# A change to a kernel

A Trainium2 kernel in raw Bass. Each change is traced through the code before it is run; then its result is given, and at the end why.

## The inputs

From the reference program:

~~~python
D_MODEL = 2048
BATCH = 1
SEQ = 512
DEPTH = 2
DEC_BATCH = 1
DEC_SEQ = 64
PAST_LEN = 512
CHUNK = 64
Q_BLOCK = 128
N_A_LAYERS = DEPTH // 2
N_B_LAYERS = DEPTH - N_A_LAYERS
FOX_HEADS = 16
FOX_HEAD_DIM = D_MODEL // FOX_HEADS
FOX_WIDTH = FOX_HEADS * FOX_HEAD_DIM
FOX_IN = 4 * FOX_WIDTH + FOX_HEADS
FOX_FORGET_BIAS = 3.0
MLA_HEADS = 16
Q_LORA_RANK = 512
KV_LORA_RANK = 512
QK_NOPE_DIM = 128
QK_ROPE_DIM = 64
V_HEAD_DIM = 128
MLA_WIDTH = MLA_HEADS * V_HEAD_DIM
MLA_IN = Q_LORA_RANK + MLA_WIDTH
MLA_SCALE = (QK_NOPE_DIM + QK_ROPE_DIM) ** -0.5
FOX_SCALE = FOX_HEAD_DIM ** -0.5
ROPE_THETA = 10000.0
NORM_EPS = 1e-6
NEG_INF = -1e30
kernel_name = 'yoco_fox_mla_streaming_encoder'
~~~

The reference program's inputs, by name, type and shape:

~~~text
x_prompt: float32 [1, 512, 2048]
x_sample: float32 [1, 64, 2048]
cache_fox_k: float32 [1, 1, 512, 16, 128]
cache_fox_v: float32 [1, 1, 512, 16, 128]
cache_fox_logf: float32 [1, 1, 512, 16]
cache_mla_ckv: float32 [1, 512, 512]
cache_mla_krope: float32 [1, 512, 64]
fox_norm_g: float32 [1, 2048]
fox_w_in: float32 [1, 2048, 8208]
fox_b_f: float32 [1, 16]
fox_q_norm_g: float32 [1, 128]
fox_k_norm_g: float32 [1, 128]
fox_w_out: float32 [1, 2048, 2048]
kv_norm_g: float32 [2048]
mla_w_dkv: float32 [2048, 576]
mla_ckv_norm_g: float32 [512]
mla_krope_norm_g: float32 [64]
mla_w_ukv: float32 [512, 16, 256]
mla_knope_norm_g: float32 [128]
mla_norm_g: float32 [1, 2048]
mla_w_in: float32 [1, 2048, 2560]
mla_qa_norm_g: float32 [1, 512]
mla_w_uq: float32 [1, 512, 16, 192]
mla_qnope_norm_g: float32 [1, 128]
mla_qrope_norm_g: float32 [1, 64]
mla_w_out: float32 [1, 2048, 2048]
~~~

## The kernel

This version passes the check below. Parts that the changes do not touch are left out, as marked.

~~~python
from contextlib import ExitStack
import numpy as np
import concourse.bass as bass
from concourse import mybir
F32 = mybir.dt.float32
F32R = mybir.dt.float32r
BF16 = mybir.dt.bfloat16
ALU = mybir.AluOpType
ACT = mybir.ActivationFunctionType
AX = mybir.AxisListType
P = 128
D_MODEL, SEQ, NEW, PAST = 2048, 512, 64, 512
HEADS, HD = 16, 128
LAT, ROPE = 512, 64
# ... lines 15 to 23 left out
SM = NT
KT = D_MODEL // P
LT = LAT // P
UK = 2
RAW_FOX = 2
TIME = SEQ + PAST + NEW
SAMP = PAST + NEW
BR = HD + ROPE
class Sig:
    def __init__(self, sem, per=1, unit=1, credit=0, ahead=0):
        self.sem, self.per, self.unit, self.credit, self.ahead = sem, per, unit, credit, ahead
# ... lines 35 to 44 left out
        return eng.matmul(out, x, ident, start=True, stop=True)
    return eng.transpose(out, x, ident)
def steps(eng, n, body):
    body(0, n == 1)
    if n > 2:
        with eng.Fori(1, n - 1) as i:
            body(i, False)
    if n > 1:
        body(n - 1, True)
class Core:
    def __init__(self, nc, ctx, dram):
        self.nc, self.ctx, self.dram = nc, ctx, dram
        self.base = (nc.sbuf_base + 63) // 64 * 64
        self.limit = nc.sbuf_usable_end
        self.X = self.base
        self.Y = self.X + 73728
        self.W = self.Y + 40960
        self.bank = [ctx.enter_context(nc.psum_tensor(f"bank{b}", [P, 512], F32)) for b in range(8)]
        self.used = []
# ... lines 64 to 75 left out
    def sem(self, name, per=1, unit=1, credit=0, ahead=0):
# ... lines 77 to 88 left out
class Gemm:
    def __init__(self, c, tag, src, steps_, units, kk, n, raw, act, gain, place, slots=2, wplace=None):
        self.slots = slots
        self.c, self.src, self.steps, self.units, self.kk, self.n, self.raws = c, src, steps_, units, kk, n, raw
        self.hi, self.lo, self.smp = act
        self.gain = gain
        assert units % raw == 0 or raw >= units * steps_
        self.raw = [place(f"{tag}_raw{i}", [P, kk, n]) for i in range(raw)]
        place = wplace or place
        self.whi = [place(f"{tag}_whi{i}", [P, kk, n], F32R) for i in range(slots)]
        self.wlo = [place(f"{tag}_wlo{i}", [P, kk, n], F32R) for i in range(slots)]
        self.arrived = [c.sem(f"{tag}_arrived{i}", units // raw, 16) for i in range(raw)]
        self.w_hi = c.sem(f"{tag}_w_hi", units)
        self.w_lo = c.sem(f"{tag}_w_lo", units)
        self.used = c.sem(f"{tag}_used", units)
        self.done = c.sem(f"{tag}_done", NT)
    def load(self, eng, h, u):
        self.w_lo.wait(eng, h, u - self.raws + 1)
        eng.dma_start(self.raw[u % self.raws][:], self.src[h, u]).then_inc(self.arrived[u % self.raws].sem, 16)
# ... lines 108 to 110 left out
        raw, hi = self.raw[u % self.raws], self.whi[u % self.slots]
# ... lines 112 to 120 left out
        raw, hi, lo = self.raw[u % self.raws], self.whi[u % self.slots], self.wlo[u % self.slots]
# ... lines 122 to 130 left out
    def multiply(self, eng, h, u, t):
        out = self.c.bank[t][:, 0:self.n]
        whi, wlo = self.whi[u % self.slots], self.wlo[u % self.slots]
        first, last = u == 0, u == self.units - 1
        for k in range(self.kk):
# ... lines 136 to 141 left out
            for i, (a, w) in enumerate(pairs):
                op = eng.matmul(out, a, w[:, k, :], start=(first and k == 0 and i == 0),
                                stop=(last and k == self.kk - 1 and i == len(pairs) - 1))
        if t == SM:
            op.then_inc(self.used.sem, 1)
        elif last:
            op.then_inc(self.done.sem, 1)
# ... lines 149 to 156 stand in the diff
        self.hi_out = c.sem(f"{tag}_hi_out")
        self.lo_out = c.sem(f"{tag}_lo_out")
    def jobs(self):
        out, last = [], {}
        for k in range(self.kt):
            out.append((self.banks[k % len(self.banks)], [k], False))
# ... lines 163 to 168 stand in the diff
        return full
    def views(self, b, ks, s):
# ... lines 171 to 173 left out
        src = self.c.bank[b][:, 0:4 * NEW].rearrange("p (k t) -> p k t", k=4)
        return src, self.smp[:, ks[0]:ks[0] + 4, 0:NEW], self.smp[:, ks[0]:ks[0] + 4, NEW:2 * NEW]
    def pe(self, eng, part=slice(None)):
        for i, b, ks, s, prev in self.jobs()[part]:
            if prev is not None:
                eng.wait_ge(self.lo_out.sem, prev + 1)
            for j, k in enumerate(ks):
                if s:
                    op = eng.transpose(self.c.bank[b][:, j * NEW:(j + 1) * NEW],
                                       self.src[0:NEW, SM, k * P:(k + 1) * P], self.ident[0:NEW, 0:NEW])
                else:
                    for t in range(NT):
                        op = eng.transpose(self.c.bank[b][:, t * P:(t + 1) * P],
                                           self.src[:, t, k * P:(k + 1) * P], self.ident[:, :])
            op.then_inc(self.turned.sem, 1)
    def act(self, eng, part=slice(None)):
        for i, b, ks, s, _ in self.jobs()[part]:
            src, hi, lo = self.views(b, ks, s)
            eng.wait_ge(self.turned.sem, i + 1)
            eng.activation(hi, src, ACT.Copy).then_inc(self.hi_out.sem, 1)
    def dve(self, eng, part=slice(None)):
        for i, b, ks, s, _ in self.jobs()[part]:
            src, hi, lo = self.views(b, ks, s)
            eng.wait_ge(self.hi_out.sem, i + 1)
            eng.tensor_tensor(lo, src, hi.bitcast(F32), ALU.subtract).then_inc(self.lo_out.sem, 1)
class Front:
# ... lines 200 to 202 left out
    def __init__(self, c, K, H, free_at):
        self.c, self.K = c, K
# ... lines 205 to 227 left out
        self.ss_mm, self.ss_out, self.root, self.rows = s("a_ss_mm"), s("a_ss_out"), s("a_root"), s("a_rows")
        self.row_mm, self.scaled = s("a_row_mm"), s("a_scaled")
        self.soft, self.logs, self.scan, self.f_neg, self.out = (s(f"a_{n}") for n in ("soft", "logs", "scan", "f_neg", "out"))
    def sp_start(self, sp, G):
        K, d = self.K, self.c.dram
# ... lines 233 to 239 left out
        sp.dma_start(K.ident[:], d["ident"]).then_inc(self.consts.sem, 16)
        for dst, name in K.loads:
            sp.dma_start(dst[:], d[name]).then_inc(self.consts.sem, 16)
        sp.dma_start(self.lf[:, SEQ:SEQ + PAST], d["cache_logf"]).then_inc(self.consts.sem, 16)
# ... lines 244 to 248 left out
    def sp_logf(self, sp):
        sp.dma_start(self.c.dram["out_logf"][:, 0:SEQ], self.lf[:, 0:SEQ]).then_inc(self.out.sem, 16)
        sp.dma_start(self.c.dram["out_logf"][:, SEQ:], self.lf[:, SEQ + PAST:]).then_inc(self.out.sem, 16)
    def pool(self, pool):
# ... lines 253 to 259 left out
        pool.tensor_tensor(self.K.rstd0[:], self.ss[:], self.half[:], ALU.pow).then_inc(self.root.sem, 1)
# ... lines 261 to 285 left out
    def dve_x(self, dve, u):
# ... lines 287 to 289 left out
        dve.tensor_tensor(self.smp[:, k, NEW:2 * NEW], self.xt[u][:, :, SEQ:], self.smp[:, k, 0:NEW].bitcast(F32),
                          ALU.subtract).then_inc(self.x_lo.sem, 1)
# ... lines 292 to 301 left out
    def dve_forget_weights(self, dve):
# ... lines 303 to 306 left out
        dve.tensor_tensor(self.wfs[:, :, 32:48], self.wf[:], self.wfs[:, :, 0:HEADS].bitcast(F32),
                          ALU.subtract).then_inc(self.wf_lo.sem, 1)
# ... lines 309 to 314 left out
    def dve_rows(self, dve):
        dve.wait_ge(self.root.sem, 1)
# ... lines 317 to 338 left out
    def dve_scan(self, dve):
        z, e, lf, F, one = self.z, self.e, self.lf, self.F, self.one
        dve.wait_ge(self.soft.sem, 2)
        dve.scalar_tensor_tensor(lf[:, 0:SEQ], z[:, 0:SEQ], 0.0, e[:, 0:SEQ], ALU.min, ALU.subtract).then_inc(self.logs.sem, 1)
        dve.scalar_tensor_tensor(lf[:, SEQ + PAST:], z[:, SEQ:], 0.0, e[:, SEQ:], ALU.min, ALU.subtract).then_inc(self.logs.sem, 1)
# ... lines 344 to 372 left out
        I = self.K.ident
# ... lines 374 to 380 left out
class Consts:
    def __init__(self, c):
# ... lines 383 to 385 left out
        self.ident = place("ident", [P, P])
# ... lines 387 to 401 left out
class FoxHead:
# ... lines 403 to 407 left out
    def __init__(self, c, K, place):
        self.c, self.K = c, K
        self.jobs = {n: (s, i) for i, (n, s) in enumerate(zip(self.NAMES, self.SLOTS))}
        self.slots = {False: dict(zip(self.NAMES, self.SLOTS)), True: dict(zip(self.NAMES, self.LAST))}
        self.raw = place("b_raw", [P, TT, 4, HD])
# ... lines 413 to 502 left out
    def act_split(self, eng, g, name):
        if name == "cache_k":
            self.ck_in.wait(eng, g, 1)
            eng.activation(self.nkhi[:, 0:PAST], self.ck[:], ACT.Copy).then_inc(self.hi_done.sem, 1)
            return
        self.wait_ready(eng, g, name)
        for src, hi, lo in self.split_views(name):
            op = eng.activation(hi, src, ACT.Copy)
        op.then_inc(self.hi_done.sem, 1)
    def dve_split(self, eng, g, name):
        self.hi_done.wait(eng, g, self.SPLITS.index(name) + 1)
        if name == "cache_k":
            eng.tensor_tensor(self.nklo[:, 0:PAST], self.ck[:], self.nkhi[:, 0:PAST].bitcast(F32),
                              ALU.subtract).then_inc(self.ck_lo.sem, 1)
            return
        for src, hi, lo in self.split_views(name):
# ... lines 519 to 532 left out
        raw = self.raw[0:NEW, SM, :, :].rearrange("p s d -> p (s d)")
# ... lines 534 to 573 left out
    def act_new_out_lo(self, eng, g):
        self.wait_ready(eng, g, "on")
        src = self.bank("on")[NEW:2 * NEW, 0:256].rearrange("p (a d) -> p a d", a=2)
        eng.activation(self.on_lo[:], src, ACT.Copy).then_inc(self.on_moved.sem, 1)
# ... lines 578 to 580 left out
    def dve_sums(self, eng, g):
        self.sq.wait(eng, g, 1)
        for n, t in ((P, slice(0, NT)), (NEW, slice(SM, TT))):
            op = eng.tensor_reduce(self.ss[0:n, 2 * t.start:2 * t.stop], self.qk2[0:n, t, :, :].rearrange("p t s d -> p (t s) d"),
                                   AX.X, ALU.add)
        op.then_inc(self.sums.sem, 1)
        self.sums.wait(eng, g, 1)
        eng.tensor_scalar(self.ss[:], self.ss[:], 1.0 / HD, EPS, ALU.mult, ALU.add).then_inc(self.var.sem, 1)
# ... lines 589 to 633 left out
    def dve_scale_gate(self, eng, g):
        self.wait_out_of(eng, g, "sb")
# ... lines 636 to 648 left out
    def dve_new_out(self, eng, g):
        self.on_moved.wait(eng, g, 1)
        src = self.bank("on")[0:NEW, 0:256].rearrange("p (a d) -> p a d", a=2)
# ... lines 652 to 656 left out
    def pe_job(self, eng, g, name):
        K, b = self.K, self.bank(name)
# ... lines 659 to 663 left out
        elif name in ("q", "k"):
            for t in range(NT):
                op = eng.transpose(b[:, t * P:(t + 1) * P], self.raw[:, t, "qk".index(name), :], K.ident[:, :])
        elif name in ("s0", "s1", "s2", "s3"):
# ... lines 668 to 674 left out
        elif name in ("sa", "sb"):
# ... lines 676 to 681 left out
        elif name == "pn":
            self.wait_out_of(eng, g, "sb")
# ... lines 684 to 714 left out
def block_b(c, K, proj):
# ... lines 716 to 718 left out
    G = Gemm(c, "b", d["w_fox"], HEADS, KT // UK, UK, 512, RAW_FOX, act, K.g_fox, place)
    H = FoxHead(c, K, place)
    A = Front(c, K, H, place.cur[0])
    o_all = K.o_fox
    U, R = G.units, G.raws
    cached = "cache_k"
    zero = H.zero
    with nc.Block() as block:
        @block.sync
        def _(sp):
# ... lines 729 to 765 left out
            for u in range(proj.G.raws):
                G.w_lo.wait(sp, HEADS - 1, U - proj.G.raws + u + 1)
# ... lines 768 to 801 left out
        def _(act_):
            def body(h, last, g):
                for s in range(5 * U):
# ... lines 805 to 820 left out
                        if s == 31:
                            act_.activation(H.warm[:], K.one_col[:], ACT.Tanh)
# ... lines 823 to 829 stand in the diff
                    if g is not None:
# ... lines 831 to 836 stand in the diff
                            H.act_tanh(act_, g)
                        for name, slot in H.slots[h is None].items():
                            if slot + 1 == s:
# ... lines 840 to 843 left out
                                elif name == "sb":
# ... lines 845 to 862 left out
                    if h is not None and s >= 5 * (U - 1) + 1:
                        t = s - 5 * (U - 1) - 1
                        if t == 0 and g is None:
                            act_.wait_ge(A.root.sem, 1)
# ... lines 867 to 884 left out
        def _(dve):
# ... lines 886 to 888 left out
            def body(h, last, g):
                for s in range(5 * U):
# ... lines 891 to 898 left out
                    if g is None:
# ... lines 900 to 907 left out
                        if s == 31:
# ... lines 909 to 915 stand in the diff
                    if g is not None:
# ... lines 917 to 922 stand in the diff
                            H.dve_values(dve, g)
# ... lines 924 to 995 left out
class OutProj:
    def __init__(self, c, K, tag, w, o, act, resid, base, finish, raw, lead, gplace=None, fplace=None):
        self.c, self.o, self.act, self.resid, self.lead = c, o, act, resid, lead
        self.ahead = None
        place = c.packer(base)
        self.G = Gemm(c, tag, w, D_MODEL // 512, KT // UK, UK, 512, raw, act, None, gplace or place)
        self.res = [place(f"{tag}_res{i}", [P, TT, 512]) for i in range(2)]
        self.tmp = place(f"{tag}_tmp", [NEW, 512])
        self.hi_o, self.lo_o = c.sem(f"{tag}_hi_o"), c.sem(f"{tag}_lo_o")
        self.res_in = [c.sem(f"{tag}_res_in{i}", 2, 16) for i in range(2)]
        self.moved, self.summed, self.rows_out = c.sem(f"{tag}_moved"), c.sem(f"{tag}_summed"), c.sem(f"{tag}_rows_out", TT)
        self.finish = finish(c, K, tag, fplace or place, self.rows_out)
# ... lines 1008 to 1011 left out
    def split_hi(self, act_, u):
        hi, _, smp = self.act
        k = slice(u * UK, (u + 1) * UK)
        act_.activation(hi[:, k, :], self.o[:, k, 0:SEQ], ACT.Copy)
        act_.activation(smp[:, k, 0:NEW], self.o[:, k, SEQ:SEQ + NEW], ACT.Copy).then_inc(self.hi_o.sem, 1)
        self.G.make_hi(act_, 0, u)
# ... lines 1018 to 1023 left out
    def split_rows_lo(self, dve, u):
# ... lines 1025 to 1027 left out
        dve.tensor_tensor(lo[:, k, :], self.o[:, k, 0:SEQ], hi[:, k, :].bitcast(F32), ALU.subtract).then_inc(self.lo_o.sem, 1)
    def split_new_lo(self, dve, u):
# ... lines 1030 to 1032 left out
        dve.tensor_tensor(smp[:, k, NEW:2 * NEW], self.o[:, k, SEQ:SEQ + NEW], smp[:, k, 0:NEW].bitcast(F32),
                          ALU.subtract).then_inc(self.lo_o.sem, 1)
    def split_lo(self, dve, u):
        hi, lo, smp = self.act
        k = slice(u * UK, (u + 1) * UK)
        dve.wait_ge(self.hi_o.sem, u + 1)
        dve.tensor_tensor(lo[:, k, :], self.o[:, k, 0:SEQ], hi[:, k, :].bitcast(F32), ALU.subtract)
        dve.tensor_tensor(smp[:, k, NEW:2 * NEW], self.o[:, k, SEQ:SEQ + NEW], smp[:, k, 0:NEW].bitcast(F32),
                          ALU.subtract).then_inc(self.lo_o.sem, 1)
        self.G.make_lo(dve, 0, u)
# ... lines 1043 to 1055 left out
    def block(self):
        c, G, F, res, tmp = self.c, self.G, self.finish, self.res, self.tmp
        moved, summed, rows_out, res_in = self.moved, self.summed, self.rows_out, self.res_in
        U, N = G.units, G.steps
# ... lines 1060 to 1151 left out
class FinishC:
    def __init__(self, c, K, tag, place, rows_out):
        self.c, self.K, self.rows_out = c, K, rows_out
        self.x1 = c.at("x1", [P, TT, D_MODEL], F32, c.Y)
        self.sq = place("c_squares", [P, TT, 512])
        self.ss4, self.ss2, self.ss = place("c_ss4", [P, TT, 4]), place("c_ss2", [P, TT, 2]), place("c_ss", [P, TT])
        self.half = place("c_half", [P, TT])
        self.T = Transposer(c, "c", self.x1, K.act, K.ident, KT, banks=(5, 6), smp_banks=(7,))
        self.squared = c.sem("c_squared", TT)
        self.stored = c.sem("c_stored", 2, 16)
        self.init, self.total = c.sem("c_init"), c.sem("c_total")
# ... lines 1163 to 1175 left out
        K = self.K
# ... lines 1177 to 1196 left out
    def part(self, u):
        a = 5 * (u // 2)
        return slice(0, 0) if u >= 6 else slice(a + 2, a + 5) if u % 2 else slice(a, a + 2)
    def act_unit(self, act_, u):
        self.T.act(act_, self.part(u))
    def dve_unit(self, dve, u):
        self.T.dve(dve, self.part(u))
# ... lines 1204 to 1215 stand in the diff
    def dve_tail(self, dve, ahead):
        for u in range(1, self.EARLY + 1):
            ahead.make_lo(dve, 0, u)
            self.T.dve(dve, self.BEHIND.get(u - 1, slice(0, 0)))
    def pe_tail(self, pe, ahead):
        for u in range(self.EARLY):
# ... lines 1222 to 1227 left out
class FinishG:
    def __init__(self, c, K, tag, place, rows_out):
        self.c, self.rows_out = c, rows_out
        self.y = [place(f"y{i}", [P, TT, 512]) for i in range(2)]
        self.stored = c.sem("g_stored", 2, 16)
# ... lines 1233 to 1253 left out
class Shared:
    def __init__(self, c):
# ... lines 1256 to 1263 left out
        self.kr = (w("kr_hi", [2 * ROPE, TIME], F32R), w("kr_lo", [2 * ROPE, TIME], F32R))
        self.f_base = w.cur[0]
        self.ql = (w("ql_hi", [P, LT, SEQ], F32R), w("ql_lo", [P, LT, SEQ], F32R), w("ql_smp", [P, LT, 2 * NEW], F32R))
# ... lines 1267 to 1270 left out
def rotate(eng, dst, x, cos, sin, tmp, wait_tmp, sig):
    H = ROPE // 2
    x1, x2 = x[..., 0:H], x[..., H:ROPE]
    for i, (a, b) in enumerate(((x1, cos), (x2, sin), (x2, cos), (x1, sin))):
        op = eng.tensor_tensor(tmp[i], a, b, ALU.mult)
    op.then_inc(sig.sem, 1)
    wait_tmp(eng)
    eng.tensor_tensor(dst[..., 0:H], tmp[0], tmp[1], ALU.subtract)
    return eng.tensor_tensor(dst[..., H:ROPE], tmp[2], tmp[3], ALU.add)
class Tail:
    pass
def block_de(c, K, S, fin, Gd, Gf):
# ... lines 1283 to 1286 left out
    Gm = Gemm(c, "m", d["w_mla"], 5, KT // UK, UK, 512, 2, K.act, K.g_mla, place, wplace=wide)
# ... lines 1288 to 1291 left out
    Ge = Gemm(c, "e", d["w_uq"], HEADS // 2, LT // UK, UK, 2 * BR, 1, S.ql, K.g_qa, place)
    assert place.cur[0] <= S.late_at
    U, N = KT // UK, HEADS // 2
    place = c.packer(S.late_at + 13824)
    raw = place("d_raw", [P, TT, LAT + ROPE])
    sq = c.at("d_sq", [P, TT, LAT + ROPE], F32, S.late_at)
    ss, rstd, half = place("d_ss", [P, 2 * TT]), place("d_rstd", [P, 2 * TT]), place("d_half", [P, 2 * TT])
    kr = place("d_kr", [P, TT, ROPE])
# ... lines 1300 to 1307 left out
    e_rt, tab = place("e_rt", [P, 4, 2, TT, H2]), place("e_tab", [P, 4, 2, TT, H2])
    e_ss, e_rstd, e_half = place("e_ss", [P, 2 * M]), place("e_rstd", [P, 2 * M]), place("e_half", [P, 2 * M])
# ... lines 1310 to 1317 stand in the diff
    added = s("d_added")
    sqd, sums, var, rst = s("d_sqd"), s("d_sums"), s("d_var", 2), s("d_rst")
# ... lines 1320 to 1322 left out
    kr_t, kr_hi, kr_lo = s("d_kr_t"), s("d_kr_hi"), s("d_kr_lo")
# ... lines 1324 to 1335 left out
    tail = Tail()
    tail.gates_stored = g_out
# ... lines 1338 to 1346 left out
    def root(pool, g):
        e_var.wait(pool, g, 2)
        pool.tensor_tensor(e_rstd[:], e_ss[:], e_half[:], ALU.pow).then_inc(e_rst.sem, 1)
    def rotate_queries(pool, g):
        sc.wait(pool, g, 2)
        e_out.wait(pool, g - 1, 2)
        x = flat(e_raw[g % 2][:])[:, :, HD:]
        for i, a in enumerate((0, H2, H2, 0)):
            op = pool.tensor_tensor(flat(e_rt[:, i, :, :, :]), x[:, :, a:a + H2], flat(tab[:, i, :, :, :]), ALU.mult)
        op.then_inc(e_prods.sem, 1)
        e_prods.wait(pool, g, 1)
        o, r4 = flat(q[:])[:, :, HD:], [flat(e_rt[:, i, :, :, :]) for i in range(4)]
        pool.tensor_tensor(o[:, :, 0:H2], r4[0], r4[1], ALU.subtract)
        pool.tensor_tensor(o[:, :, H2:], r4[2], r4[3], ALU.add).then_inc(done.sem, 1)
# ... lines 1361 to 1364 left out
    def dve_sum_up(dve, g):
        e_sqd.wait(dve, g, 1)
        v = flat(e_sq[:])
        dve.tensor_reduce(e_ss[:, 0:M], v[:, :, 0:HD], AX.X, ALU.add)
        dve.tensor_reduce(e_ss[:, M:], v[:, :, HD:], AX.X, ALU.add).then_inc(e_sums.sem, 1)
        e_sums.wait(dve, g, 1)
        dve.tensor_scalar(e_ss[:, 0:M], e_ss[:, 0:M], 1.0 / HD, EPS, ALU.mult, ALU.add).then_inc(e_var.sem, 1)
        dve.tensor_scalar(e_ss[:, M:], e_ss[:, M:], 1.0 / ROPE, EPS, ALU.mult, ALU.add).then_inc(e_var.sem, 1)
    def dve_scale(dve, g):
        e_rst.wait(dve, g, 1)
        v = flat(e_raw[g % 2][:])
        x = v[:, :, HD:]
        dve.tensor_tensor(x, x, wide_to(e_rstd[:, M:], ROPE), ALU.mult).then_inc(sc.sem, 1)
        e_out.wait(dve, g - 1, 2)
        dve.tensor_tensor(flat(q[:])[:, :, 0:HD], v[:, :, 0:HD], wide_to(e_rstd[:, 0:M], HD), ALU.mult).then_inc(sc.sem, 1)
    with nc.Block() as block:
        @block.sync
        def _(sp):
# ... lines 1383 to 1388 left out
            for G, n in seq:
                for u in left(G, n):
# ... lines 1391 to 1395 left out
                    if (G, n, u) == (Gm, 0, 4):
# ... lines 1397 to 1400 left out
                        sp.dma_start(d["out_kr"][:, 0:NT, :], kr[:, 0:NT, :]).then_inc(out.sem, 16)
                        sp.dma_start(d["out_kr"][0:NEW, SM, :], kr[0:NEW, SM, :]).then_inc(out.sem, 16)
# ... lines 1403 to 1410 left out
                    if (G, n, u) == (Ge, 6, 0):
                        Gm.w_lo.wait(sp, 4, U)
# ... lines 1413 to 1420 left out
        def _(pool):
# ... lines 1422 to 1424 left out
            pool.memset(S.kr[1][:].bitcast(F32), 0.0).then_inc(init.sem, 1)
# ... lines 1426 to 1434 left out
            pool.wait_ge(Tq.lo_out.sem, len(Tq.jobs()))
# ... lines 1436 to 1444 left out
            for i, (t, a) in enumerate(((S.cos, 0), (S.sin, H2), (S.cos, H2), (S.sin, 0))):
# ... lines 1446 to 1460 stand in the diff
                if G is Ge:
# ... lines 1462 to 1473 left out
                elif G is Gd or n == 0:
                    a, w = (n * 288, 288) if G is Gd else (0, LAT)
                    if (G, n) == (Gd, 0):
# ... lines 1477 to 1483 stand in the diff
                                        scale=K.rstd1[:, t:t + 1]).then_inc(took.sem, 1)
# ... lines 1485 to 1501 left out
            for j, (G, n) in enumerate(seq):
                for u in left(G, n):
                    if u > left(G, n).start:
                        G.make_hi(act_, n, u)
                    if G is Gm and n < 2 and u == 1:
# ... lines 1507 to 1510 left out
                    if (G, n, u) == (Gm, 0, 3):
# ... lines 1512 to 1526 stand in the diff
                        act_squares(act_, n - 1)
                    if (G, n, u) == (Ge, 7, 0):
                        act_.wait_ge(pc_in.sem, 16)
                        Gm.used.wait(act_, 4, U)
# ... lines 1531 to 1536 left out
        def _(dve):
# ... lines 1538 to 1563 left out
            for j, (G, n) in enumerate(seq):
                for u in left(G, n):
                    if u > left(G, n).start:
                        G.make_lo(dve, n, u)
                    if G is Gm and n < 2 and u == 2:
                        sqd.wait(dve, n, 1)
# ... lines 1570 to 1575 stand in the diff
                            x = raw[:, t, 0:LAT]
                            if n == 0:
# ... lines 1578 to 1581 left out
                    if (G, n, u) == (Gm, 0, 3):
# ... lines 1583 to 1587 left out
                        rotate(dve, kr[:, :, :], raw[:, :, LAT:], S.cos[:, 0, :, :], S.sin[:, 0, :, :],
                               [rt[:, i, :, :] for i in range(4)], lambda e: e.wait_ge(prods.sem, 1), prods).then_inc(kr_done.sem, 1)
                    if (G, n, u) == (Gm, 0, 4):
                        dve.wait_ge(init.sem, 3)
# ... lines 1592 to 1606 stand in the diff
                        dve_scale(dve, 2 * n - 3)
                    if G is Ge and n % 2 and u == 1:
                        dve_sum_up(dve, n - 1)
                    if (G, n, u) == (Ge, 7, 0):
                        dve.wait_ge(past_hi.sem, 2)
                        dve.tensor_tensor(S.pc[1][:], pc[:], S.pc[0][:].bitcast(F32), ALU.subtract).then_inc(past_lo.sem, 1)
# ... lines 1613 to 1622 stand in the diff
                last, m = seq[j - 1] if j else (None, 0)
                for u in left(G, n):
                    G.w_lo.wait(pe, n, u + 1)
                    if (G, n, u) == (Ge, 0, 0):
                        pe.wait_ge(Tq.lo_out.sem, len(Tq.jobs()))
                    for t in range(TT):
                        if u == 0 and last is Ge:
                            e_took.wait(pe, m, t + 1) if t < SM else e_took_smp.wait(pe, m, 1)
                        elif u == 0 and last is Gm and m:
                            gated.wait(pe, m - 1, t + 1)
                        elif u == 0 and last:
                            took.wait(pe, j - 1, t + 1) if t < SM else took_smp.wait(pe, j - 1, 1)
# ... lines 1635 to 1651 stand in the diff
             "p3", "T5", "pn", "p2", "p1", "T6", "on", "p0", "g", "T7", "ont", "qn", "qr", "o"]
    NEXT = ("qn", "qr")
    FINAL = ["kp", (0, 0), (0, 1), "s3", "ka", (0, 2), "s2", "new", (0, 3), "s1", "s0", (0, 4), "sa", "sb", (1, 0), (1, 1),
             "p3", (1, 2), "pn", "p2", "p1", (1, 3), (1, 4), (2, 0), "on", "p0", (2, 1), "g", (2, 2), "ont", (2, 3), (2, 4),
             (3, 0), "o", *((u, t) for u in range(3, KT // UK) for t in range(TT) if (u, t) != (3, 0))]
    JOBS = [n for n in ORDER if n[0] != "T"]
    SPLITS = ["kp", "ka", "new", "p3", "pn", "p2", "p1", "p0", "qn", "qr"]
    HALF = [slice(0, NT), slice(NT, 2 * NT + 1)]
    KV = 2 * NT + 1
    def __init__(self, c, K, S, G, xplace):
        self.c, self.K, self.S = c, K, S
        self.G = G
# ... lines 1664 to 1698 left out
        self.use = [sum(1 for i in range(len(self.JOBS)) if i % 3 == b) for b in range(3)]
# ... lines 1700 to 1767 left out
    def pe_tile(self, eng, h, tau, par):
        S, G = self.S, self.G
        whi, wlo = G.whi[par], G.wlo[par]
        bank = self.c.bank[tau // 2]
# ... lines 1772 to 1790 left out
        K, S, b, v = self.K, self.S, self.bank(name), self.v_own[par]
# ... lines 1792 to 1796 left out
        I = K.ident
# ... lines 1798 to 1807 left out
        elif name in ("kp", "ka"):
# ... lines 1809 to 1811 left out
        elif name in ("s0", "s1", "s2", "s3"):
# ... lines 1813 to 1819 left out
        elif name in ("sa", "sb"):
# ... lines 1821 to 1853 left out
    def act_job(self, eng, g, name, dst):
# ... lines 1855 to 1859 left out
        elif name in self.SPLITS:
# ... lines 1861 to 1869 left out
        elif name == "on":
            self.wait_ready(eng, g, name)
            src = self.bank(name)[NEW:2 * NEW, 0:256].rearrange("p (a d) -> p a d", a=2)
            eng.activation(self.on_lo[:], src, ACT.Copy).then_inc(self.on_moved.sem, 1)
# ... lines 1874 to 1903 left out
        G = self.G
# ... lines 1905 to 1908 left out
    def dve_weights(self, eng, h, par):
        G = self.G
        G.w_hi.wait(eng, h, 1)
        eng.tensor_tensor(G.wlo[par][:], G.raw[0][:], G.whi[par][:].bitcast(F32), ALU.subtract).then_inc(G.w_lo.sem, 1)
    def value_views(self, b, par):
# ... lines 1914 to 1916 left out
        src = self.c.bank[b][:, :].rearrange("p (t n) -> p t n", t=2)[:, :, HD:]
        return src, v[:, t:t + 2, 0, :], v[:, t:t + 2, 1, :]
    def act_values(self, eng, h, b, par):
        src, hi, _ = self.value_views(b, par)
        op = eng.activation(hi, src, ACT.Copy)
        op.then_inc(self.v_hi.sem, 1)
    def dve_job(self, eng, g, name, dst):
# ... lines 1924 to 1929 left out
        elif name in ("sa", "sb"):
# ... lines 1931 to 1946 left out
        elif name == "on":
            self.on_moved.wait(eng, g, 1)
            src = b[0:NEW, 0:256].rearrange("p (a d) -> p a d", a=2)
# ... lines 1950 to 1954 left out
    def dve_scale_gate(self, eng, g):
        self.wait_out_of(eng, g, "sb")
# ... lines 1957 to 1970 left out
    def dve_sums(self, eng, h, half):
        a, z = self.HALF[half].start, self.HALF[half].stop
        self.squared.wait(eng, h, half + 1)
        eng.tensor_scalar(self.ss[:, a:z], self.ss[:, a:z], 1.0 / HD, EPS, ALU.mult, ALU.add).then_inc(self.var.sem, 1)
    def dve_keys(self, eng, h, half):
        self.rst.wait(eng, h, half + 1)
        for t in range(self.HALF[half].start, self.HALF[half].stop):
            n = P if t < 2 * NT else NEW
            src = self.c.bank[t // 2][:, (t % 2) * 256:(t % 2) * 256 + HD] if t < 2 * NT else self.kv_new[:, 0:HD]
            op = eng.scalar_tensor_tensor(self.k[0:n, t, :], src, self.rstd[0:n, t:t + 1], self.S.gkn[0:n, :], ALU.mult, ALU.mult)
        op.then_inc(self.keys.sem, 1)
    def dve_values(self, eng, h, b, par):
        self.v_hi.wait(eng, h, b + 1)
        src, hi, lo = self.value_views(b, par)
        eng.tensor_tensor(lo, src, hi.bitcast(F32), ALU.subtract).then_inc(self.v_lo.sem, 1)
def block_f(c, K, S, G, tail):
# ... lines 1987 to 1989 left out
    H = MlaHead(c, K, S, G, xplace)
# ... lines 1991 to 1995 left out
    proj = OutProj(c, K, "g", d["w_out2"], o_all, act, d["x1"], S.f_base, FinishG, raw=2, lead=KT // UK,
# ... lines 1997 to 2002 stand in the diff
            def load_q(g):
                if started(g):
                    H.wait_ready(sp, g - 1, "new")
                sp.dma_start(H.q[:], d["queries"][g]).then_inc(H.q_in.sem, 16)
            def load_gate(g):
                if started(g):
                    H.wait_ready(sp, g - 1, "ont")
                cols = bass.ds(g * HD, HD) if not isinstance(g, int) else slice(g * HD, (g + 1) * HD)
# ... lines 2011 to 2021 stand in the diff
            G.w_lo.wait(sp, HEADS - 1, 1)
            for u in range(G2.raws):
                G2.load(sp, 0, u)
            load_q(HEADS - 1)
            load_gate(HEADS - 1)
            for u in range(U):
                proj.load_next(sp, 0, u)
            H.wait_ready(sp, HEADS - 1, "o")
            proj.load_res(sp, 0)
        @block.gpsimd
        def _(pool):
            pool.memset(H.ss[:], 1.0).then_inc(H.zero.sem, 1)
            pool.memset(H.rs[:], 1.0).then_inc(H.zero.sem, 1)
            pool.memset(H.half[:], -0.5).then_inc(H.zero.sem, 1)
# ... lines 2036 to 2049 stand in the diff
                for name in H.ORDER if h is not None else H.FINAL:
                    if isinstance(name, tuple):
                        u, t = name
                        if t == 2 and u + 1 < U - 1:
                            proj.split_hi(act_, u + 1)
                        if (u, t) == (U - 3, 2):
                            H.wait_out_of(act_, g, "o")
                            proj.split_rows_hi(act_, U - 1)
# ... lines 2058 to 2081 left out
                    if h is not None:
                        if name == "kp" and not last:
                            H.act_weights(act_, h + 1, 1 - par)
                        if name == "sb":
                            if g is not None:
                                H.wait_out_of(act_, g - 1, "o")
# ... lines 2088 to 2094 stand in the diff
            act_.wait_ge(H.zero.sem, 1)
            body(0, False, None, 0)
            act_.wait_ge(H.zero.sem, 7)
            with act_.Fori(0, HEADS // 2 - 1) as pair:
                body(pair * 2 + 1, False, pair * 2, 1)
                body(pair * 2 + 2, False, pair * 2 + 1, 0)
# ... lines 2101 to 2103 left out
        def _(dve):
            for bank_free in H.free:
                bank_free.grant(dve)
            def body(h, last, g, par):
# ... lines 2108 to 2114 stand in the diff
                            proj.split_new_lo(dve, U - 1)
                        if (u, t) == (U - 2, 2):
# ... lines 2117 to 2128 left out
                    elif name == "T8" and h is not None:
                        H.dve_new(dve, h)
# ... lines 2131 to 2158 stand in the diff
            body(None, True, HEADS - 1, 0)
        @block.tensor
        def _(pe):
            def body(h, last, g, par):
                for name in H.ORDER if h is not None else H.FINAL:
                    if isinstance(name, tuple):
                        u, t = name
                        if u == 0:
                            H.v_lo.wait(pe, g, t + 1)
                        proj.multiply(pe, u, t)
                    elif name in H.NEXT:
                        if h is not None:
                            H.pe_job(pe, h - 1, name, par)
                    elif name[0] != "T":
                        if g is not None:
                            H.pe_job(pe, g, name, 1 - par)
                    elif h is not None:
                        H.pe_tile(pe, h, int(name[1]), par)
# ... lines 2177 to 2184 left out
def program(nc, dram):
    with ExitStack() as ctx:
        c = Core(nc, ctx, dram)
        K = Consts(c)
        proj = OutProj(c, K, "c", dram["w_out1"], K.o_fox, K.act, dram["x"], c.W, FinishC, raw=RAW_FOX, lead=KT // UK)
# ... lines 2190 to 2192 left out
        S = Shared(c)
        Gd = Gemm(c, "d", dram["w_dkv"], 2, KT // UK, UK, 288, 2, K.act, K.g_kv, c.packer(S.late_at))
        proj.ahead = Gd
# ... lines 2196 to 2199 left out
        tail = block_de(c, K, S, proj.finish, Gd, Gf)
# ... lines 2201 to 2265 left out
def kernel(**inputs):
# ... lines 2267 to 2270 left out
    dram = {n: nc.dram_tensor(n, list(v.shape), F32, kind="ExternalInput").ap() for n, v in arrays.items()}
    dram.update({n: nc.dram_tensor(n, s, F32, kind="ExternalOutput").ap() for n, s in OUTS.items()})
    dram.update({n: nc.dram_tensor(n, s, F32, kind="Internal").ap() for n, s in SCRATCH.items()})
# ... lines 2274 to 2282 left out
~~~

## The check

Each version is built for the chip and then run in the instruction-level simulator with its race detector on. The run must end, and the outputs must be finite and agree with the reference within bounds. A version can fail by a data race, a semaphore race, a deadlock, NaN or inf, wrong values, a read of memory that it has not written, or a refusal by the build. The simulator fills memory that was never written with NaN and refuses most reads of bytes that still belong to an earlier tile.

## Change 1, to the kernel above

~~~diff
--- before.py
+++ after.py
@@ -149,8 +149,8 @@
 def three(hi_a, lo_a, hi_b, lo_b):
     return [(hi_a, hi_b), (hi_a, lo_b), (lo_a, hi_b)]
 class Transposer:
-    def __init__(self, c, tag, src, act, ident, kt, banks=(0, 1, 2, 3), smp_banks=(4, 5)):
-        self.banks, self.smp_banks = banks, smp_banks
+    def __init__(self, c, tag, src, act, ident, kt, banks=(0, 1, 2, 3), smp_banks=(4, 5), order=None):
+        self.banks, self.smp_banks, self.order = banks, smp_banks, order
         self.c, self.src, self.ident, self.kt = c, src, ident, kt
         self.hi, self.lo, self.smp = act
         self.turned = c.sem(f"{tag}_turned")
@@ -163,6 +163,8 @@
             if k % 4 == 3:
                 out.append((self.smp_banks[(k // 4) % len(self.smp_banks)], list(range(k - 3, k + 1)), True))
         full = []
+        if self.order:
+            out = [out[i] for i in self.order]
         for i, (b, ks, s) in enumerate(out):
             full.append((i, b, ks, s, last.get(b)))
             last[b] = i
@@ -823,7 +825,7 @@
                     if h is not None and last and s == 5 * (U - 1):
                         G.used.wait(act_, h, U - 1)
                         proj.split_hi(act_, 0)
-                    if h is None and (s == 0 or s > 5 and s % 5 == 1) and s // 5 + 1 < U - 1:
+                    if h is None and (s == 0 or s > 10 and s % 5 == 1) and s // 5 + 1 < U - 1:
                         proj.split_hi(act_, s // 5 + 1)
                     if h is None and s == 5 * (U - 2) + 1:
                         proj.G.make_hi(act_, 0, U - 1)
@@ -831,6 +833,8 @@
                         if s == 0:
                             H.act_squares(act_, g)
                             H.act_split(act_, g, cached)
+                            if h is None:
+                                proj.split_hi(act_, 2)
                         if s == 3:
                             H.act_values(act_, g)
                         if s == 4:
@@ -909,7 +913,7 @@
                             A.dve_scan(dve)
                     if h is not None and last and s == 5 * (U - 1):
                         proj.split_lo(dve, 0)
-                    if h is None and (s == 0 or s > 5 and s % 5 == 1) and s // 5 + 1 < U - 1:
+                    if h is None and (s == 0 or s > 10 and s % 5 == 1) and s // 5 + 1 < U - 1:
                         proj.split_lo(dve, s // 5 + 1)
                     if h is None and s == 5 * (U - 2) + 1:
                         proj.G.make_lo(dve, 0, U - 1)
@@ -917,6 +921,8 @@
                         if s == 0:
                             H.dve_sums(dve, g)
                             H.dve_split(dve, g, cached)
+                            if h is None:
+                                proj.split_lo(dve, 2)
                         if s == 2:
                             H.dve_norm(dve, g)
                         if s == 4:
@@ -1204,12 +1210,12 @@
     def pe_unit(self, pe, u):
         self.T.pe(pe, self.part(u))
     BEHIND = {1: slice(15, 17), 2: slice(17, 19), 3: slice(19, 20)}
-    EARLY = 6
+    EARLY = 7
     def act_tail(self, act_, ahead):
         for u in range(1, self.EARLY + 1):
             ahead.make_hi(act_, 0, u)
             self.T.act(act_, self.BEHIND.get(u - 1, slice(0, 0)))
-            if u == 4:
+            if u == 5:
                 self.act_step(act_, 3)
     def dve_ready(self, dve, n):
         pass
@@ -1310,8 +1316,10 @@
     assert place.cur[0] <= K.base, (place.cur[0], K.base)
     wide_to = lambda x, n: x.rearrange("p (m o) -> p m o", o=1).broadcast_to([P, M, n])
     flat = lambda y: y.rearrange("p h t d -> p (h t) d")
-    Tc = Transposer(c, "tc", raw, S.c, K.ident, LT, banks=(5, 6), smp_banks=(7,))
-    Tq = Transposer(c, "tq", raw, S.ql, K.ident, LT, banks=(5, 6), smp_banks=(7,))
+    Tc = Transposer(c, "tc", raw, S.c, K.ident, LT, banks=(5, 6), smp_banks=(7,), order=(0, 1, 4, 2, 3))
+    Tq = Transposer(c, "tq", raw, S.ql, K.ident, LT, banks=(5, 6), smp_banks=(7,), order=(0, 1, 4, 2, 3))
+    halves = {6: slice(0, 3), 7: slice(3, 5)}
+    kr_at = {6: (slice(SEQ + PAST, TIME), c.bank[7][0:ROPE, 4 * NEW:5 * NEW]), 7: (slice(0, SEQ), c.bank[7][0:ROPE, 0:SEQ])}
     s = c.sem
     init, loads, pc_in = s("d_init"), s("d_loads", unit=16), s("d_pc_in")
     took, took_lo, took_smp = s("d_took", NT), s("d_took_lo"), s("d_took_smp")
@@ -1446,15 +1454,10 @@
                 gain = S.gqr[:, a:a + H2].rearrange("p (o d) -> p o d", o=1).broadcast_to([P, M, H2])
                 pool.tensor_tensor(flat(tab[:, i, :, :, :]), flat(t[:]), gain, ALU.mult).then_inc(e_init.sem, 1)
             pool.wait_ge(e_init.sem, N_INIT)
-            for g in range(N - 1):
+            for g in range(N - 2):
                 root(pool, g)
-                if g < N - 2:
-                    rotate_queries(pool, g)
-            def begin(pool):
-                rotate_queries(pool, N - 2)
-                root(pool, N - 1)
-            tail.pool_begin = begin
-            tail.pool_end = lambda pool: rotate_queries(pool, N - 1)
+                rotate_queries(pool, g)
+            tail.root, tail.rotate = root, rotate_queries
         @block.scalar
         def _(act_):
             def take(G, n):
@@ -1477,7 +1480,7 @@
                         act_.wait_ge(init.sem, 3)
                     if G is Gm:
                         act_.wait_ge(out.sem, 64)
-                        act_.wait_ge(kr_lo.sem, 1)
+                        act_.wait_ge(kr_lo.sem, 2)
                     for t in range(NT):
                         G.done.wait(act_, n, t + 1)
                         act_.activation(raw[:, t, a:a + w], c.bank[t][:, 0:w], ACT.Copy,
@@ -1512,15 +1515,15 @@
                         act_.wait_ge(loads.sem, 16 * n_loads)
                         act_.activation(S.kr[0][0:ROPE, SEQ:SEQ + PAST], pkr[:], ACT.Copy)
                         act_.activation(S.kr[0][ROPE:, SEQ:SEQ + PAST], pkr[:], ACT.Copy).then_inc(past_hi.sem, 1)
-                    if (G, n, u) == (Gm, 0, 6):
-                        Tc.act(act_)
-                        act_.wait_ge(kr_t.sem, 2)
+                    if (G, n) == (Gm, 0) and u in halves:
+                        Tc.act(act_, halves[u])
+                        act_.wait_ge(kr_t.sem, u - 5)
+                        cols, src = kr_at[u]
                         for r in (slice(0, ROPE), slice(ROPE, 2 * ROPE)):
-                            act_.activation(S.kr[0][r, 0:SEQ], c.bank[5][0:ROPE, 0:SEQ], ACT.Copy)
-                            op = act_.activation(S.kr[0][r, SEQ + PAST:], c.bank[6][0:ROPE, 0:NEW], ACT.Copy)
+                            op = act_.activation(S.kr[0][r, cols], src, ACT.Copy)
                         op.then_inc(kr_hi.sem, 1)
-                    if (G, n, u) == (Gm, 1, 6):
-                        Tq.act(act_)
+                    if (G, n) == (Gm, 1) and u in halves:
+                        Tq.act(act_, halves[u])
                     if G is Gm and n >= 2 and u == 1:
                         act_squares(act_, 2 * n - 3)
                     if G is Ge and n % 2 and u == 1:
@@ -1570,6 +1573,7 @@
                         if n == 0:
                             dve.tensor_reduce(ss[:, TT:], sq[:, :, LAT:], AX.X, ALU.add)
                         dve.tensor_reduce(ss[:, 0:TT], sq[:, :, 0:LAT], AX.X, ALU.add).then_inc(sums.sem, 1)
+                    if G is Gm and n < 2 and u == 3:
                         rst.wait(dve, n, 1)
                         dve.wait_ge(loads.sem, 16 * n_loads)
                         for t in range(TT):
@@ -1592,15 +1596,14 @@
                         dve.wait_ge(past_hi.sem, 1)
                         dve.tensor_tensor(S.kr[1][0:ROPE, SEQ:SEQ + PAST], pkr[:], S.kr[0][0:ROPE, SEQ:SEQ + PAST].bitcast(F32),
                                           ALU.subtract).then_inc(past_lo.sem, 1)
-                    if (G, n, u) == (Gm, 0, 6):
-                        Tc.dve(dve)
-                        dve.wait_ge(kr_hi.sem, 1)
-                        dve.tensor_tensor(S.kr[1][0:ROPE, 0:SEQ], c.bank[5][0:ROPE, 0:SEQ],
-                                          S.kr[0][0:ROPE, 0:SEQ].bitcast(F32), ALU.subtract)
-                        dve.tensor_tensor(S.kr[1][0:ROPE, SEQ + PAST:], c.bank[6][0:ROPE, 0:NEW],
-                                          S.kr[0][0:ROPE, SEQ + PAST:].bitcast(F32), ALU.subtract).then_inc(kr_lo.sem, 1)
-                    if (G, n, u) == (Gm, 1, 6):
-                        Tq.dve(dve)
+                    if (G, n) == (Gm, 0) and u in halves:
+                        Tc.dve(dve, halves[u])
+                        dve.wait_ge(kr_hi.sem, u - 5)
+                        cols, src = kr_at[u]
+                        dve.tensor_tensor(S.kr[1][0:ROPE, cols], src, S.kr[0][0:ROPE, cols].bitcast(F32),
+                                          ALU.subtract).then_inc(kr_lo.sem, 1)
+                    if (G, n) == (Gm, 1) and u in halves:
+                        Tq.dve(dve, halves[u])
                     if G is Gm and n >= 2 and u == 1:
                         dve_sum_up(dve, 2 * n - 3)
                     if G is Gm and n >= 2 and u == 3:
@@ -1613,10 +1616,9 @@
                 nxt, m = seq[j + 1] if j + 1 < len(seq) else (Gf, 0)
                 nxt.make_lo(dve, m, 0)
                 take(G, n)
-                if G is Ge and n % 2:
+                if G is Ge and n % 2 and n < N - 1:
                     dve_scale(dve, n - 1)
-            tail.dve_sums = lambda dve: dve_sum_up(dve, N - 1)
-            tail.dve_scale = lambda dve: dve_scale(dve, N - 1)
+            tail.dve_sums, tail.dve_scale = dve_sum_up, dve_scale
         @block.tensor
         def _(pe):
             for j, (G, n) in enumerate(seq):
@@ -1635,17 +1637,22 @@
                         G.multiply(pe, n, u, t)
                     if (G, n, u) == (Gm, 0, 5):
                         pe.wait_ge(normed.sem, 1)
-                        Tc.pe(pe)
-                        pe.wait_ge(Tc.lo_out.sem, len(Tc.jobs()))
+                        Tc.pe(pe, halves[6])
                         pe.wait_ge(kr_done.sem, 1)
+                        pe.transpose(kr_at[6][1], kr[0:NEW, SM, :], K.ident[0:NEW, 0:NEW]).then_inc(kr_t.sem, 1)
+                    if (G, n, u) == (Gm, 0, 6):
+                        Tc.pe(pe, halves[7])
+                        pe.wait_ge(Tc.lo_out.sem, 3)
+                        pe.wait_ge(kr_lo.sem, 1)
                         for t in range(NT):
-                            op = pe.transpose(c.bank[5][0:ROPE, t * P:(t + 1) * P], kr[:, t, :], K.ident[:, :])
+                            op = pe.transpose(c.bank[7][0:ROPE, t * P:(t + 1) * P], kr[:, t, :], K.ident[:, :])
                         op.then_inc(kr_t.sem, 1)
-                        pe.transpose(c.bank[6][0:ROPE, 0:NEW], kr[0:NEW, SM, :], K.ident[0:NEW, 0:NEW]).then_inc(kr_t.sem, 1)
                     if (G, n, u) == (Gm, 1, 5):
                         pe.wait_ge(normed.sem, 2)
-                        pe.wait_ge(kr_lo.sem, 1)
-                        Tq.pe(pe)
+                        pe.wait_ge(kr_lo.sem, 2)
+                        Tq.pe(pe, halves[6])
+                    if (G, n, u) == (Gm, 1, 6):
+                        Tq.pe(pe, halves[7])
     return tail
 class MlaHead:
     ORDER = ["kp", "T0", "T1", "s3", "ka", "T2", "s2", "new", "T3", "s1", "s0", "T8", "sa", "sb", "T4",
@@ -1997,6 +2004,7 @@
                    gplace=lambda name, shape, dt=F32: c.at(name, shape, dt, next(homes)), fplace=c.packer(c.X + 36864))
     G2, U = proj.G, KT // UK
     started = lambda g: not isinstance(g, int) or g > 0
+    LAST_TWO = (HEADS // 2 - 2, HEADS // 2 - 1)
     with nc.Block() as block:
         @block.sync
         def _(sp):
@@ -2011,11 +2019,14 @@
                 for q, t in ((P, slice(0, NT)), (NEW, slice(SM, TT))):
                     sp.dma_start(H.gate[0:q, t, :], d["gates"][0:q, t, cols]).then_inc(H.g_in.sem, 16)
             G.load(sp, 1, 0)
-            tail.sp(sp, HEADS // 2 - 2)
             load_q(0)
-            tail.sp(sp, HEADS // 2 - 1)
             load_gate(0)
-            with sp.Fori(1, HEADS - 1) as h:
+            for h in (1, 2):
+                G.load(sp, h + 1, 0)
+                load_q(h)
+                tail.sp(sp, LAST_TWO[h - 1])
+                load_gate(h)
+            with sp.Fori(3, HEADS - 1) as h:
                 G.load(sp, h + 1, 0)
                 load_q(h)
                 load_gate(h)
@@ -2036,14 +2047,18 @@
             for x in (H.ptn[:], H.v_past[:, NT, :, :], H.pt[NT - 1][0][:], H.pt[NT - 1][1][:]):
                 pool.memset(x.bitcast(F32), 0.0).then_inc(H.zero.sem, 1)
             pool.wait_ge(H.zero.sem, 7)
-            tail.pool_begin(pool)
-            def body(h, last):
+            tail.root(pool, LAST_TWO[0])
+            def body(h):
                 for half, t in enumerate(H.HALF):
                     H.var.wait(pool, h, half + 1)
                     pool.tensor_tensor(H.rstd[:, t], H.ss[:, t], H.half[:, t], ALU.pow).then_inc(H.rst.sem, 1)
-                if isinstance(h, int) and h == 0:
-                    tail.pool_end(pool)
-            steps(pool, HEADS, body)
+            body(0)
+            tail.rotate(pool, LAST_TWO[0])
+            tail.root(pool, LAST_TWO[1])
+            body(1)
+            tail.rotate(pool, LAST_TWO[1])
+            with pool.Fori(2, HEADS) as h:
+                body(h)
         @block.scalar
         def _(act_):
             def body(h, last, g, par):
@@ -2088,7 +2103,7 @@
                             H.keys.wait(act_, h, 1)
                             for b in (0, 1):
                                 H.act_values(act_, h, b, par)
-                        if name == "sb" and last:
+                        if name == "p1" and last:
                             G.done.wait(act_, h - 1, NT)
                             proj.split_hi(act_, 0)
             tail.act(act_)
@@ -2108,7 +2123,7 @@
                 for name in H.ORDER if h is not None else H.FINAL:
                     if isinstance(name, tuple):
                         u, t = name
-                        if t == 2 and u + 1 < U - 1:
+                        if t == (2 if u else 3) and u + 1 < U - 1:
                             proj.split_lo(dve, u + 1)
                         if (u, t) == (U - 3, 2):
                             proj.split_rows_lo(dve, U - 1)
@@ -2131,28 +2146,33 @@
                     if h is not None:
                         if name == "s0":
                             H.dve_sums(dve, h, 0)
-                            if g is None:
-                                tail.dve_scale(dve)
                         if name == "sb":
                             H.dve_keys(dve, h, 0)
+                            if g is None:
+                                tail.dve_scale(dve, LAST_TWO[0])
                         if name == "s3" and not last:
                             H.dve_weights(dve, h + 1, 1 - par)
                         if name == "p1":
                             for b in (0, 1):
                                 H.dve_values(dve, h, b, par)
+                        if name == "T7":
+                            H.dve_sums(dve, h, 1)
+                            if g is None:
+                                tail.dve_sums(dve, LAST_TWO[1])
+                            elif isinstance(g, int) and g == 0:
+                                tail.dve_scale(dve, LAST_TWO[1])
                             if last:
                                 H.new_done.wait(dve, h, 1)
                                 proj.split_lo(dve, 0)
-                        if name == "T7":
-                            H.dve_sums(dve, h, 1)
                     if g is not None and name == "kp":
                         H.dve_keys(dve, g, 1)
                         for b in (2, 3, 4):
                             H.dve_values(dve, g, b, 1 - par)
-            tail.dve_sums(dve)
             dve.wait_ge(H.zero.sem, 7)
             body(0, False, None, 0)
-            with dve.Fori(0, HEADS // 2 - 1) as pair:
+            body(1, False, 0, 1)
+            body(2, False, 1, 0)
+            with dve.Fori(1, HEADS // 2 - 1) as pair:
                 body(pair * 2 + 1, False, pair * 2, 1)
                 body(pair * 2 + 2, False, pair * 2 + 1, 0)
             body(HEADS - 1, True, HEADS - 2, 1)
~~~

### Trace

1. The hunks, in the diff's order.
- Transposer: an optional `order` permutes the job list before `last` is computed.
- `block_b`: with `h is None`, `proj.split_hi` and `split_lo` of unit 2 move from s=6 to s=0.
- FinishC: `EARLY` goes from 6 to 7, and `act_step(act_, 3)` moves to u=5.
- `block_de`: Tc and Tq get order (0,1,4,2,3) and two `halves`. The rotary key transposes move from banks 5 and 6 to bank 7. `kr_lo` counts to 2. The norm part moves from u=2 to u=3.
- The tail of E: `root`, `rotate` and `dve_scale` for g=6 and 7, and `dve_sums` for g=7, are spread over heads 0 to 2 of `block_f`.
- `block_f`: sp, pool and dve peel heads. The first output split moves to "p1" on act and "T7" on dve, and unit 1's low split moves to (0,3).

2. Transposer order. With kt=4, `out` is k0 on bank 5, k1 on 6, k2 on 5, k3 on 6 and the sample on 7. The new numbering is 0:k0/5, 1:k1/6, 2:sample/7, 3:k2/5 with prev 0, 4:k3/6 with prev 1. `last` is built after the permutation, so job 3 waits `lo_out` 1 and job 4 waits `lo_out` 2. All engines read the same list. The numbering closes.

3. `block_b`, unit 2 at s=0. Could act stall? `proj.split_hi(act_, 2)` ends in `self.G.make_hi(act_, 0, u)`, which writes `whi[0]`, the slot of unit 0. That slot is free after the multiply at t=SM, s=4. Act and dve may therefore sit at s=0 until PE has passed s=4. A cycle needs a PE job of head 15 placed before that multiply and fed by `H.dve_norm(dve, g)` at s=2. The slot numbers in `LAST` and the body of `make_hi` are left out. The order of `hi_o` stays 0,1,2,3 on both engines. This remains a possible stall that no printed line establishes.

4. FinishC. `for u in range(1, self.EARLY + 1)` now prepares units 1 to 7; U is 8, so unit 7 exists. PE multiplies 0 to 6, leaving unit 7 for the next block. `left` and the matching loads are left out. `if u > left(G, n).start` skips a second preparation if `left` starts at 7. `act_step(3)` one unit later stays on the same engine, ahead of the block's end.

5. Norm at u=3. `rst.wait(dve, n, 1)` and the loop to `normed` now precede the (Gm,0,3) hook, in the same dve trip. The rotation and `kr_done` follow. PE wants `normed` only after u=5. Closed.

6. First half of Tc. After unit 5 PE runs `Tc.pe(pe, halves[6])`, jobs 0, 1 and 2. Job 2 writes four sample blocks to bank 7 columns 0:256, partitions 0:128, and increments `turned` to 3. Next stands `pe.wait_ge(kr_done.sem, 1)`, then `pe.transpose(kr_at[6][1], ...)` into `c.bank[7][0:ROPE, 4 * NEW:5 * NEW]`, columns 256:320, partitions 0:64.
Act runs `Tc.act(act_, halves[6])`: for job 2 it waits `turned` 3 and reads bank 7 columns 0:256. Dve then waits `hi_out` 3 and reads the same columns.
Which wait puts act's read after the PE write? `turned` 3 comes from the sample job, before the rotary write. `kr_t` 1 is awaited only after all of `Tc.act`. Which wait puts the PE write after the reads? `kr_done` comes from dve's u=3 hook, before dve reaches the Tc job; `lo_out` 3 is not awaited until the next half. So neither direction is ordered.
The columns are disjoint, but the bank and quadrants 0 and 1 are shared. The Trainium skill's PSUM page says a TensorE write and a ScalarE or VectorE read on one bank and quadrant collide even at disjoint columns, and asks for a guard by bank.

7. Could timing keep them apart? Act first moves jobs 0 and 1, 512 columns each, while PE needs only one short transpose if `kr_done` is already met. On that schedule the PE write comes first. It is not an ordering: no semaphore holds act for it. The old code had no such pair, since it waited for all of `Tc.lo_out` before writing banks 5 and 6.

8. Second half of Tc. PE writes jobs 3 and 4, then waits `lo_out` 3 and `kr_lo` 1 before filling bank 7 columns 0:512. Those cover the sample reads by act and dve and both rotary reads. Here the bank is guarded. Act at u=7 waits `kr_t` 2 and reads `c.bank[7][0:ROPE, 0:SEQ]`; dve waits `kr_hi` 2. Closed.

9. Tq. PE waits `kr_lo` 2. Dve issues it after `Tc.dve(dve, halves[7])`, so banks 5, 6 and 7 are drained. Act's overwrite of `raw` waits `kr_lo` 2 as well. Tq has no rotary write beside its sample job.

10. Is there a cycle in these hooks? PE's unit 6 needs the weights of 6, which dve makes before its u=6 hook. Unit 7 is alike. PE's wait for `kr_lo` 1 needs only that u=6 hook. No cycle.

11. E's tail. Pool: root(6), body(0), rotate(6), root(7), body(1), rotate(7). Dve: scale(6) at "sb" of head 0, after keys that need `rst` (0,1); pool gives it after root(6). sum_up(7) at "T7" rewrites `e_ss` after scale(6), which awaited root(6). scale(7) at "T7" of head 1 needs root(7), which needs rotate(6) and `e_var` of 7, both available. It also needs `e_out` of 6: sp sends it after `load_q(1)`, whose wait is for "new" of head 0, early in PE's second body. rotate(7) follows `var` (1,2), issued before scale(7). No cycle. `e_sq` now has to live until "T7" of head 0; the placement of MlaHead is left out.

12. Peeled loops. Dve runs 0, 1, 2, pairs 1 to 6 (heads 3 to 14), then 15. Pool runs 0, 1, then 2 to 15. Sp runs 1, 2, then 3 to 14. Counts agree. In the last head, act splits at "p1" and dve at "T7", later in ORDER. In FINAL dve's unit 1 split after (0,3) still precedes (1,0). Closed.

13. Weighing. The clearest fault is step 6: PE's sample rotary transpose into bank 7 against act's and dve's reads of bank 7, with no wait in either direction. It is unordered on every schedule, though a checker that compares only bytes would miss it. The stall of step 3 and the lifetime in step 11 rest on unseen lines. The forecast is a PSUM bank conflict, with real room for a pass.

Verdict before the run: it fails with a data race (chance of passing: 46 in 100).

### Result

The version failed with a data race.

~~~text
PsumBankConflict: PSUM bank conflict (core 0): Activation READ(bank7) and the earlier PE WRITE(bank7) both use PSUM bank 7, partitions 0-31, and nothing orders them: the earlier instruction is PE instruction #6255 and engine Activation is only synchronized with PE instructions through #6254.
Prior Instruction I-6156 :  PE Matmult wait:S[d_kr_done]>=1 out=[dt.float32@bank7_set+256:[[512, 64], [1, 64]]] in=[dt.float32@ident_49_set:[[128, 64], [1, 64]], dt.float32@d_kr_4510_set+256:[[320, 64], [1, 64]]] start_tensor_calc=True stop_tensor_calc=True is_transpose=True tile_size=(64, 64) tile_position=(0, 0)  update:S[d_kr_t]++1
Current Instruction I-4897 : ACT Activation wait:S[tc_turned]>=3 out=[dt.float32r@c_smp_2964_set:[[512, 128], [128, 4], [1, 64]]] in=[dt.float32@bank7_set:[[512, 128], [1, 256]], 0, 1, 0] func=ActivationFunctionType.Copy  update:S[tc_hi_out]++1
~~~

## Trying a fix

Step 6 found this fault: PE #6255, the `kr_at[6][1]` transpose waiting only for `d_kr_done` 1, writes bank 7, while Activation I-4897 reads the sample there after `tc_turned` 3, which orders PE only through #6254. Moving the `Tc.lo_out` 3 wait ahead of that write also parts dve's sample read from act's rotary read.

~~~diff
--- before.py
+++ after.py
@@ -1639,9 +1639,9 @@
                         pe.wait_ge(normed.sem, 1)
                         Tc.pe(pe, halves[6])
+                        pe.wait_ge(Tc.lo_out.sem, 3)
                         pe.wait_ge(kr_done.sem, 1)
                         pe.transpose(kr_at[6][1], kr[0:NEW, SM, :], K.ident[0:NEW, 0:NEW]).then_inc(kr_t.sem, 1)
                     if (G, n, u) == (Gm, 0, 6):
                         Tc.pe(pe, halves[7])
-                        pe.wait_ge(Tc.lo_out.sem, 3)
                         pe.wait_ge(kr_lo.sem, 1)
                         for t in range(NT):
~~~

`lo_out` 3 follows dve's sample read, which follows act's through `hi_out` 3, so the rotary write and both later rotary reads come after them. Act and dve reach their u=6 hooks without PE's unit 6, and neither needs `kr_t` before `lo_out` 3, so no cycle appears. The second half keeps the earlier wait by PE's program order. The remaining risk is a hidden fault in the unseen lifetime of `e_sq` or in `block_b`'s early split; a pass is more likely. Chance of passing: 74 in 100.

The patched version passed the check.

The run confirms that ordering the sample rotary write behind `lo_out` 3 suffices for the check; the patched version was not run on a chip. The patch cures the fault. It gives up the overlap of PE's rotary write with the draining of the sample job, and holds PE before unit 6; the hook after unit 6 was another place for that write, which was not tried. The forecast's reach to the u=6 hooks leans partly on the left-out `make_hi`.

## Why change 1 failed

PSUM is guarded by bank and quadrant: the Trainium skill's PSUM page counts a TensorE write and another engine's read there at the same time as a collision, even at disjoint columns. Before the change `pe.wait_ge(Tc.lo_out.sem, len(Tc.jobs()))` stood ahead of every rotary transpose.

A run on a chip could go wrong: by that page an overlap in time raises `PSUM_COLLISION`, and the colliding reads mostly get wrong data. Whether the two overlap on a chip was not tried.

The trace in hindsight. The forecast was right, and step 6 decided it. It did not name a second pair that the same missing wait left open: act's rotary read of bank 7 against dve's sample read. Step 7's "On that schedule the PE write comes first" agrees with the message, which calls the PE write the earlier one, and was rightly not used as an order. Step 3 is too narrow where it says that a cycle needs a job fed by `H.dve_norm(dve, g)`: work that act does after its split, such as `H.act_values(act_, g)` at s=3, could feed such a job too. Steps 3, 4 and 11 left doubts that rest on left-out lines. The patched version leaves those parts as they were and passed, so the check found no stall or lifetime fault in them.

To carry over. When an access is placed in a PSUM bank and quadrant that another engine still reads or writes, check that something orders the two, a read against a read included; disjoint columns do not separate them.
